# A change to a kernel

A Trainium2 kernel in raw Bass. Each change is traced through the code before it is run; then its result is given, and at the end why.

## The inputs

From the reference program:

~~~python
D_MODEL = 1024
BATCH = 1
SEQ = 256
DEPTH = 1
CHUNK = 64
MIX_WIDTH = D_MODEL
POOL_WIDTH = D_MODEL // 2
POOL_GROUPS = 4
POOL_GROUP_DIM = POOL_WIDTH // POOL_GROUPS
POOL_WINDOWS = (2, 4, 8, 16)
GDN_WIDTH = MIX_WIDTH - POOL_WIDTH
GDN_HEADS = 4
GDN_HEAD_DIM = GDN_WIDTH // GDN_HEADS
CONV_WIDTH = 4
D_FF = 4 * D_MODEL
EPS = 1e-6
IN_WIDTH = POOL_WIDTH + 4 * GDN_WIDTH + 2 * GDN_HEADS
DEPTH_2 = 2
N_MIXERS = 2
N_LAYERS_A = (DEPTH_2 + 1) // 2
N_LAYERS_B = DEPTH_2 // 2
SGU_BLOCK = 128
SGU_WIDTH = 2 * D_MODEL
SGU_GROUPS = 16
SGU_GROUP_DIM = SGU_WIDTH // SGU_GROUPS
RWKV_HEAD_DIM = 64
RWKV_HEADS = D_MODEL // RWKV_HEAD_DIM
DECAY_LORA = 64
AAA_LORA = 64
MV_LORA = 32
GATE_LORA = 128
FFN_HIDDEN = 4 * D_MODEL
RMS_EPS = 1e-6
LN_EPS = 1e-5
GN_EPS = 64e-5
_drawn_inputs = setup_inputs
def setup_inputs(seed=0):
    out = dict(first_inputs(seed))
    for name, value in second_inputs(seed + 1).items():
        if name != "x":
            out[name + "_2"] = value
    return out
def setup_inputs(seed=0):
    import zlib
    import numpy as np
    out = dict(_drawn_inputs(seed))
    spreads = {}
    factors = {'norm_mix': 2.822,
     'gdn_norm': 6.502,
     'norm_mlp': 3.088,
     'sgu_b_in_2': 4.931,
     'sgu_ln_g_2': 3.876,
     'sgu_ln_b_2': 8.0,
     'rwkv_w_lora_a_2': 8.0,
     'rwkv_w_lora_b_2': 8.0,
     'rwkv_a0_2': 5.141,
     'rwkv_ln_g_2': 5.074,
     'rwkv_ln_b_2': 8.0}
    for name, (base, spread) in spreads.items():
        noise = np.random.default_rng([zlib.crc32(name.encode()), seed]).standard_normal(out[name].shape)
        drawn = base * np.exp(spread * noise) if base else spread * noise
        out[name] = __import__('jax').numpy.asarray(drawn.astype(out[name].dtype))
    for name, factor in factors.items():
        out[name] = (out[name] * factor).astype(out[name].dtype)
    return out
~~~

## The kernel

This version passes the check below. Parts that the changes do not touch are left out, as marked.

~~~python
from contextlib import ExitStack
import concourse.bass as bass
import numpy as np
from concourse import mybir
F32 = mybir.dt.float32
F32R = mybir.dt.float32r
ALU = mybir.AluOpType
ACT = mybir.ActivationFunctionType
AX_X = mybir.AxisListType.X
P = 128
T = 256
D = 1024
KT = D // P
CH = T // P
EPS = 1e-6
FF = 4 * D
FCH = FF // 512
# ... lines 18 to 25 left out
UNIT = 2048
# ... lines 27 to 30 left out
U_SGU = U_FFN1 + 4 * FCH
U_SGO = U_SGU + 16
U_FFN2 = U_SGO + 8
U_LORA = U_FFN2 + 4 * FCH
# ... lines 35 to 37 left out
U_END = U_FFN3 + 4 * FCH
# ... lines 39 to 74 left out
class Chain:
    def __init__(self, engine, semaphore):
        self.engine, self.semaphore, self.n = engine, semaphore, 0
    def add(self, instruction):
        instruction.then_inc(self.semaphore, 1)
        self.n += 1
        return self.n
    def settle(self, n=None):
        self.engine.wait_ge(self.semaphore, self.n if n is None else n)
# ... lines 84 to 86 left out
def build_on(ctx, nc, dram, out, last_phase):
    def sb(name, shape, dtype=F32):
        return ctx.enter_context(nc.sbuf_tensor("sb_" + name, shape, dtype))
    def sem(name):
        return ctx.enter_context(nc.semaphore(name))
    PHASES = ["mixer", "ffn1", "sgu", "ffn2", "rwkv", "end"]
    on = {p: PHASES.index(p) <= PHASES.index(last_phase) for p in PHASES}
    n_units = {"mixer": U_FFN1, "ffn1": U_SGU, "sgu": U_FFN2, "ffn2": U_LORA, "rwkv": U_FFN3,
               "end": U_END}[last_phase]
    raw = [sb(f"raw{s}", [P, UNIT]) for s in range(RING)]
    whi = [sb(f"w_high{s}", [P, UNIT], F32R) for s in range(RING)]
    wlo = [sb(f"w_low{s}", [P, UNIT], F32R) for s in range(RING)]
    low_at = nc.sbuf_base - RING * UNIT * 4
    over_low = [nc.alloc_sbuf_tensor_at(f"sb_over_low{s}", [P, UNIT], F32, offset=low_at + 4 * UNIT * s)
                for s in range(RING)]
    x = sb("x", [P, KT, T])
    vec = sb("vectors", [P, NV])
    cm = sb("constants", [P, NCM])
    shared = sb("shared", [P, 3 * UNIT])
# ... lines 106 to 113 stand in the diff
    over_hid = place("over_hidden", 2 * UNIT, [P, UNIT])
    ARENA = 16896
    arena = sb("arena", [P, ARENA])
    arena_at = nc.sbuf_base - 4 * ARENA
    def in_arena(name, start, shape, dtype):
        return nc.alloc_sbuf_tensor_at("sb_" + name, shape, dtype, offset=arena_at + 4 * start)
    banks = ctx.enter_context(nc.psum_tensor("banks", [P, 4096], F32))
    bank = [banks[:, 512 * b:512 * b + 512] for b in range(8)]
    def carve(start, *shape):
# ... lines 123 to 139 left out
    ident, ones = cmat("ident"), sb("ones", [P, P])[:, :]
    f32 = lambda ap: ap.bitcast(F32)
    two = lambda ap: ap.rearrange("p (a b) -> p a b", a=2)
# ... lines 143 to 167 left out
    ss_done = sem("square_sums")
    r_done = sem("scales")
# ... lines 170 to 177 left out
    box_sum = sem("trailing_sums")
    kqn_done, prod_ps = sem("keys_queries_normalised"), sem("products_in_psum")
    tr_ps, tr_done = sem("transposed_in_psum"), sem("transposed")
    pool_sum, pool_ps = sem("pooled"), sem("pool_mixed_in_psum")
    step_ps, step_sb = sem("step_in_psum"), sem("step_taken")
    z_done = sem("gate_z")
    lt_ready = sem("l_transposed")
# ... lines 185 to 191 stand in the diff
    wo_done = sem("mixer_outputs_used")
    stored = sem("stored")
    MX = Buffers()
    MX.pre, MX.pre_v = carve(0, 8, T + 3), carve(14424, 4, T + 3)
    MX.WT, MX.mix = carve(0, 8, P), carve(1040, 4, T)
    MX.pu = carve(2072, 4, T + 16)
    MX.qkv = carve(3160, 12, T)
# ... lines 199 to 218 left out
    MX.D = over_hid[:, 1024:2048]
# ... lines 220 to 237 left out
    FB = Buffers()
    FB.r, FB.h = carve(0, 4, T), carve(1024, 4, T)
    FB.sq = carve(2048, KT, T)
    FB_AT = [14336, 10248, 14336]
    FB.r2, FB.ss = [carve(o, T) for o in FB_AT], [carve(o + T, T) for o in FB_AT]
    FB.t = [[carve(o + 512 + 512 * i, 2, T) for i in range(2)] for o in FB_AT]
    SG = Buffers()
# ... lines 245 to 249 left out
    SG.T = carve(12288, GT, P)
    SG.r = [carve(14336 + T * i, T) for i in range(2)]
    SG.ss = [carve(14848 + T * i, T) for i in range(2)]
# ... lines 253 to 259 left out
    r_sq = sem("relu_squared")
# ... lines 261 to 263 left out
    mask_done, rs_ps, norm_done = sem("spatial_masked"), sem("spatial_row_sums"), sem("normalised")
    g_done, x_folded, rc_ps, u_raw = (sem(n) for n in (
        "gating_norms", "gating_squares_folded", "gating_scales_in_psum", "u_in"))
    FFN_A = [A_FFN1, A_FFN2, A_FFN3]
    FFN_X = [X_MIX, X_SGU, X_RWKV]
    FFN_XO = [X_FFN1, X_FFN2, X_FFN3]
    FFN_G = ["norm_mlp", "norm_ffn_g0", "norm_ffn_g1"]
# ... lines 271 to 276 stand in the diff
    RD = {"sgu": 7, "rwkv": 9, "final": 10}
    la_hi = [in_arena(f"lora_high{i}", 2056 + 4096 * i, [P, KT, 2 * P], F32R) for i in range(2)]
    la_lo = [in_arena(f"lora_low{i}", 4104 + 4096 * i, [P, KT, 2 * P], F32R) for i in range(2)]
    h_hi2, h_lo2 = (in_arena("mixer_input_" + n, o, [P, KT, T + 2], F32R) for n, o in (("high", 14368), ("low", 12296)))
    RW = Buffers()
    RW.H = carve(0, KT, T + 1)
# ... lines 283 to 285 left out
    RW.w0, RW.lb = over_hid[:, 0:D], over_hid[:, D:2 * D]
    RW.g_lb = carve(5128, D)
# ... lines 288 to 293 left out
    RW.LD = carve(12296, CH, D)
# ... lines 295 to 368 left out
    def _(sp):
        def load(u, s, srcs, i=None, i_step=0):
            if i is None:
# ... lines 372 to 380 left out
        def outer(u, view, k):
            s = u % RING
            load(u, s, [(two(raw[s][:, :]), view[:, k:k + 2, :])])
        def mlp(j, after_loop=lambda: None):
# ... lines 385 to 394 left out
            def chunk(i):
                for q in range(4):
# ... lines 397 to 401 left out
                    else:
                        load(u, s, [(two(raw[s][:, :]), down[:, bass.ds(i * 4 + (q - 2) * 2, 2), :])], i, 4)
# ... lines 404 to 406 left out
            with sp.Fori(1 if j == 1 and on["rwkv"] else 0, FCH - 1) as i:
                chunk(i)
            after_loop()
            outer(u0 + 4 * FCH - 2, down, 4 * FCH - 4)
            outer(u0 + 4 * FCH - 1, down, 4 * FCH - 2)
# ... lines 412 to 475 left out
    def _(pool):
        chain = Chain(pool, pool_chain)
# ... lines 478 to 481 left out
        pool.memset(MX.D, 0.0).then_inc(blocks_set, 1)
# ... lines 483 to 521 left out
    def _(act):
        chain = Chain(act, act_chain)
        def high(u, i=None):
# ... lines 525 to 534 left out
            nc.scalar.activation(whi[s][:], raw[s][:], ACT.Copy).then_inc(hi_done, 1)
        def rsqrt_of_sums(dst, ps, n, eps=EPS):
# ... lines 537 to 545 left out
        for k in range(KT):
            act.wait_ge(x_in[k // 4], 16)
            nc.scalar.activation(act_hi[:, k, :], x[:, k, :], ACT.Copy, scale=vcol("norm_mix", k)).then_inc(a_hi, 1)
        def high_half(j, t):
            act.wait_ge(landed[j] if t else half_landed[j], 16)
            nc.scalar.activation(half_of(whi[j], t), half_of(raw[j], t), ACT.Copy).then_inc(hi_done if t else hi_half, 1)
        def x_squares(h):
            hs = slice(4 * h, 4 * h + 4)
            nc.scalar.activation(MX.sq[:, hs, :], x[:, hs, :], ACT.Square).then_inc(x_squared, 1)
# ... lines 555 to 562 left out
        nc.scalar.activation(wab_hi[:], MX.wab[:], ACT.Copy).then_inc(ab_col, 1)
        act.wait_ge(ss_done, 1)
        act.wait_ge(const_set, 1)
        rsqrt_of_sums(MX.rB, bank[7][:, 0:T], D).then_inc(r_done, 1)
        s = MX.s
        def first_tap(i):
            act.wait_ge(proj_out, CONV_UNITS[i] + 1)
            for t in (2 * i, 2 * i + 1):
                pre = MX.pre[:, t, :] if t < 8 else MX.pre_v[:, t - 8, :]
                nc.scalar.activation(MX.qkv[:, t, :], pre[:, 3:T + 3], ACT.Copy, scale=tap_weight(t, 0))\
                    .then_inc(conv_first, 1)
        def silu(i):
# ... lines 575 to 577 left out
            if i < 4:
                act.wait_ge(silu_done, i + 1)
                nc.scalar.activation(MX.sq[:, 2 * i:2 * i + 2, :], kq, ACT.Square).then_inc(sq_done, 1)
        def scale_of(i):
            act.wait_ge(ss_done, 2 + i)
            rsqrt_of_sums(MX.sq[:, 2 * i:2 * i + 2, :], two(bank[4 + i % 2][:]), 1.0).then_inc(r_done, 1)
        eight = lambda ap: ap.rearrange("p (a b) -> p a b", a=8)
        def take_x(n, dst, src):
            act.wait_ge(inv_x_ps, n)
            nc.scalar.activation(dst, eight(src), ACT.Copy).then_inc(inv_x, 1)
# ... lines 588 to 597 left out
        chain.add(nc.scalar.activation(s[5], s[1], ACT.Exp, scale=-1.0))
        chain.add(nc.scalar.activation(s[4][:, 0, :], vcol("a_log", 0, 4), ACT.Exp))
        chain.settle()
        chain.add(nc.scalar.activation(s[2], s[2], ACT.Exp, scale=-1.0))
# ... lines 602 to 617 left out
        for b in range(4):
            rows = slice(32 * b, 32 * b + 32)
            last = nc.scalar.activation(in_blocks(MX.D)[rows, :, 0:8].rearrange("p i n -> p n i"),
                                        MX.LT[rows, :, 32 * b:32 * b + 32], ACT.Copy)
        last.then_inc(mx_diag, 1)
        act.wait_ge(blocks_set, 3)
        for b in range(0, P, 32):
            last = nc.scalar.activation(MX.L4[b:b + 16, :, 16:32], MX.LT[b:b + 16, :, b + 16:b + 32], ACT.Copy)
# ... lines 626 to 633 left out
        for b in (0, 32):
            last = nc.scalar.activation(MX.W6[b:b + 32, :, b:b + 32],
                                        MX.Wc[b:b + 32, :, 0:8].rearrange("p c n -> p n c"), ACT.Copy)
# ... lines 637 to 641 left out
        for b in range(4):
            last = nc.scalar.activation(MX.WT[:, :, 32 * b:32 * b + 32],
                                        MX.E[:, :, 0:8].rearrange("p i n -> p n i"), ACT.Copy,
# ... lines 645 to 647 left out
        nc.scalar.activation(MX.W6[32:64, :, 0:32], eight(bank[5][32:64, T:2 * T]), ACT.Copy).then_inc(inv_w, 1)
# ... lines 649 to 657 left out
        for m in range(CH):
            act.wait_ge(tr_ps, 2 + m)
            nc.scalar.activation(MX.Vt[:, 4 * m:4 * m + 4, :], bank[2 + m][:].rearrange("p (a b) -> p a b", a=4),
                                 ACT.Copy).then_inc(tr_done, 1)
# ... lines 662 to 666 left out
        nc.scalar.activation(MX.S[:], bank[7][:].rearrange("p (a b) -> p a b", a=4), ACT.Copy).then_inc(step_sb, 1)
        high(12)
        for g in range(NPOOL):
# ... lines 670 to 672 left out
            nc.scalar.activation(act_hi[:, g, :], two(bank[2 + g // 2][:])[:, g % 2, :], ACT.Copy,
# ... lines 674 to 677 left out
        for h in range(2):
            act.wait_ge(step_ps, 5 + h)
            nc.scalar.activation(MX.R[:].rearrange("p (a c) b -> p a (c b)", a=4)[:, 2 * h:2 * h + 2, :],
                                 two(bank[h][:]), ACT.Square).then_inc(sq_done, 1)
        high(13)
        for h in range(2):
            act.wait_ge(ss_done, 6 + h)
            rsqrt_of_sums(MX.rko[:, 2 * h:2 * h + 2, :], two(bank[6 + h][:]), P).then_inc(r_done, 1)
        for h in range(NGDN):
            act.wait_ge(step_sb, 5 + h)
            nc.scalar.activation(act_hi[:, 4 + h, :], MX.mix[:, h, :], ACT.Copy).then_inc(a_hi, 1)
        if on["ffn1"]:
            high(U_OUT + 4)
            high(U_OUT + 5)
        def mlp(j):
            u0, xd, h0 = FFN_U[j], FFN_X[j], FFN_H[j]
            for k in range(KT):
# ... lines 695 to 700 left out
                elif k in (0, 4):
                    act.wait_ge(wo_done, k // 4 + 1)
                elif k == 6:
                    act.wait_ge(w_used, u0)
                nc.scalar.activation(act_hi[:, k, :], x[:, k, :], ACT.Copy, scale=vcol(FFN_G[j], k)).then_inc(a_hi, 1)
            if j == 2:
                high(u0 + 1)
# ... lines 708 to 740 stand in the diff
            if j == 1 and on["rwkv"]:
                for i in range(1, FCH - 2):
                    body(i)
                    if i in (2, 3):
                        n = i - 2
                        act.wait_ge(la_scaled, n + 1)
                        nc.scalar.activation(la_hi[n][:], RW.la_sc[n], ACT.Copy).then_inc(la_hi_done, 1)
            else:
                with act.Fori(1, FCH - 2) as i:
                    body(i)
            body(FCH - 2, last=True)
            for s in range(2):
                body_end(s)
        if on["ffn1"]:
            mlp(0)
        if on["sgu"]:
            act.wait_ge(g_done, 1)
            for k in range(KT):
                act.wait_ge(x_done, X_FFN1 + k // 2 + 1)
                nc.scalar.activation(act_hi[:, k, :], x[:, k, :], ACT.Copy, scale=SG.g[:, k:k + 1]).then_inc(a_hi, 1)
            nc.scalar.activation(SG.sq[0][:], x[:], ACT.Square).then_inc(sq_done, 1)
            high(U_SGU + 2)
            for k in range(KT):
                last = nc.scalar.activation(SG.sq[1][:, k, :], x[:, k, :], ACT.Square, scale=vcol("norm_final", k))
            last.then_inc(sq_done, 1)
            high(U_SGU + 3)
            act.wait_ge(ss_done, SS["sgu"] + 1)
            rsqrt_of_sums(SG.r[0], bank[6][:, 0:T], D).then_inc(r_done, 1)
            act.wait_ge(norm_done, 1)
            rsqrt_of_sums(SG.r[1], SG.r[1], D).then_inc(r_done, 1)
# ... lines 771 to 777 left out
            def gated_high(q):
# ... lines 779 to 782 left out
                nc.scalar.activation(hid_hi[:, 2 * s:2 * s + 2, :], SG.y[s][:], ACT.Copy).then_inc(h_hi, 1)
# ... lines 784 to 796 left out
            for q in range(1, 8):
                if q > 1:
                    gated_high(q)
                if q <= 4 or (q <= 6 and on["ffn2"]):
                    high(U_SGO + 3 + q)
        if on["ffn2"]:
            mlp(1)
        if on["rwkv"]:
            for c in range(4):
                act.wait_ge(x_done, X_FFN2 + c + 1)
                for k in (2 * c, 2 * c + 1):
                    nc.scalar.activation(h_hi2[:, k, 1:T + 1], x[:, k, :], ACT.Copy, scale=vcol("norm_mix_g1", k))\
                        .then_inc(a_hi, 1)
                nc.scalar.activation(RW.sq[:, 2 * c:2 * c + 2, :], x[:, 2 * c:2 * c + 2, :], ACT.Square).then_inc(sq_done, 1)
            high(U_RKV + 2)
            act.wait_ge(ss_done, SS["rwkv"] + 1)
            rsqrt_of_sums(RW.rB, bank[6][:, 0:T], D).then_inc(r_done, 1)
            nc.scalar.preload_act_table_set("sigmoid_and_others")
            def mix_part(q, k, xs):
                p = 8 * MIXES[3 + q] + k
                nc.scalar.activation(xs[:, k, :], RW.H[:, k, 1:T + 1], ACT.Copy, scale=RW.omm[:, p:p + 1])\
                    .then_inc(xs_part, 1)
            def mixed_high(q, k, xs):
# ... lines 820 to 824 left out
                nc.scalar.activation(act_hi[:, k, :], xs[:, k, :], ACT.Copy).then_inc(a_hi, 1)
            def take_keys(c):
                act.wait_ge(w_used, U_RKV + c + 1)
                nc.scalar.activation(RW.K[:, 2 * c:2 * c + 2, :], two(bank[c % 2][:]), ACT.Copy).then_inc(k_taken, 1)
            def key_squares(c):
# ... lines 830 to 832 left out
                for t in range(2):
                    k = 2 * c + t
                    last = nc.scalar.activation(RW.a[:, k, :], RW.K[:, k, :], ACT.Square, scale=vcol("k_k", k))
                last.then_inc(ks_done, 1)
            def key_scales(c):
                act.wait_ge(kn_ps, c + 1)
                ks = RW.a[:, 2 * c:2 * c + 2, :]
                chain.add(nc.scalar.activation(ks, two(bank[6 + c % 2][:]), ACT.Relu, bias=epst[:, 4:5]))
# ... lines 841 to 844 left out
            def gate_a(c):
                act.wait_ge(ag_ps, c + 1)
                for t in range(2):
                    k = 2 * c + t
                    last = nc.scalar.activation(RW.A[:, k, :], two(bank[AG_BANKS[c]][:])[:, t, :], ACT.Sigmoid,
                                                bias=vcol("a0", k))
                last.then_inc(ag_done, 1)
            def decays(k):
                act.wait_ge(cum_ps, k + 2)
                b0 = CUM_BANKS[k]
                ps = banks[:, 512 * b0:512 * b0 + 1024].rearrange("p (k n) -> p k n", k=2)[:, :, 0:2 * (P + 1)]\
# ... lines 856 to 859 left out
            def take_values(c):
                act.wait_ge(w_used, U_RKV + 8 + c + 1)
                nc.scalar.activation(RW.V[:, 2 * c:2 * c + 2, :], two(bank[c % 2][:]), ACT.Copy).then_inc(v_taken, 1)
            def values_by_token(c):
                act.wait_ge(vt_ps, c + 1)
                nc.scalar.activation(RW.vtok[:, :, c * 256:c * 256 + 256], two(bank[2 + c][:]), ACT.Copy)\
                    .then_inc(vt_done, 1)
            def diagonals(q):
                act.wait_ge(pair_ps, 2 * q + 2)
                b0 = (4, 6)[q % 2]
                src = banks[:, 512 * b0:512 * b0 + 1024].rearrange("p (a b) -> p a b", a=8)
                for b in range(4):
                    rows = slice(32 * b, 32 * b + 32)
                    last = nc.scalar.activation(RW.DB[rows, :, 8 * q:8 * q + 8].rearrange("p i n -> p n i"),
                                                src[rows, :, 32 * b:32 * b + 32], ACT.Copy)
# ... lines 875 to 934 left out
            def take_x(q, l):
                act.wait_ge(inv_x_ps, XD + 2 * q + l + 1)
                act.wait_ge(inv_d_ps, XD + 2 * q + l - 1)
                if l == 0:
                    nc.scalar.activation(RW.X5[:], eight(bank[0][:, 0:T]), ACT.Copy).then_inc(inv_x, 1)
                else:
                    nc.scalar.activation(RW.X6[64:P, :, :], eight(bank[0][64:P, :]), ACT.Copy).then_inc(inv_x, 1)
            def take_w(q):
                act.wait_ge(inv_d_ps, XD + 2 * q + 1)
                nc.scalar.activation(RW.W6[32:64, :, 0:32], eight(bank[1][32:64, T:2 * T]), ACT.Copy).then_inc(inv_w, 1)
# ... lines 945 to 950 left out
            def spread_w(q):
# ... lines 952 to 957 left out
                nc.scalar.activation(RW.W5[:], w, ACT.Copy).then_inc(wide_w, 1)
                for b in range(2):
                    rows = slice(32 * b, 32 * b + 32)
                    nc.scalar.activation(RW.W6[rows, :, rows], w[rows, :, :], ACT.Copy).then_inc(wide_w, 1)
# ... lines 962 to 968 left out
            def copied(p, name, dst, src):
                act.wait_ge(tail_ps, ps_at(p, name))
                nc.scalar.activation(dst, src, ACT.Copy).then_inc(tail_act, 1)
# ... lines 972 to 983 left out
            def output_high(ks):
                for k in ks:
                    act.wait_ge(out_done, k // 2 + 1)
                    nc.scalar.activation(act_hi[:, k, :], RW.R[:, k, :], ACT.Copy).then_inc(a_hi, 1)
# ... lines 988 to 993 left out
            nc.scalar.activation(RW.L6[0:64, :, :], left[0:64, :, 64:P], ACT.Copy).then_inc(l_masked, 1)
# ... lines 995 to 1026 left out
        if on["end"]:
            mlp(2)
            for c in range(3):
                act.wait_ge(x_done, X_FFN3 + c + 1)
                nc.scalar.activation(FB.sq[:, 2 * c:2 * c + 2, :], x[:, 2 * c:2 * c + 2, :], ACT.Square).then_inc(sq_done, 1)
            act.wait_ge(x_tile, 1)
            nc.scalar.activation(FB.sq[:, 6, :], x[:, 6, :], ACT.Square).then_inc(sq_done, 1)
            act.wait_ge(x_done, X_FFN3 + 4)
            nc.scalar.activation(FB.sq[:, 7, :], x[:, 7, :], ACT.Square).then_inc(sq_done, 1)
            act.wait_ge(ss_done, SS["final"] + 1)
            rsqrt_of_sums(FB.r2[2], bank[6][:, 0:T], D).then_inc(r_done, 1)
    @block.vector
    def _(dve):
        chain = Chain(dve, dve_chain)
        def low(u, i=None):
            s = u % RING
            dve.wait_ge(hi_done, u + 1 if i is None else i * 4 + (u + 1))
# ... lines 1044 to 1073 left out
        def take_pre(i):
# ... lines 1075 to 1077 left out
            nc.vector.tensor_tensor(pre[:, :, 3:T + 3], two(bank[j % 2][:]), rB2, ALU.mult).then_inc(proj_out, 1)
# ... lines 1079 to 1180 left out
        chain.add(nc.vector.transpose(MX.B, MX.D))
# ... lines 1182 to 1260 left out
        for g in range(NPOOL):
            dve.wait_ge(a_hi, A_OUT + 2 * (g // 2) + 2)
            nc.vector.scalar_tensor_tensor(act_lo[:, g, :], two(bank[2 + g // 2][:])[:, g % 2, :], vcol("pool_scale", g),
                                           f32(act_hi[:, g, :]), ALU.mult, ALU.subtract).then_inc(a_lo, 1)
# ... lines 1265 to 1269 left out
        for h in range(4):
            dve.wait_ge(r_done, 6 + h // 2)
            chain.add(nc.vector.scalar_tensor_tensor(MX.mix[:, h, :], two(bank[h // 2][:])[:, h % 2, :],
# ... lines 1273 to 1275 left out
        for h in range(NGDN):
            dve.wait_ge(a_hi, A_OUT + 4 + h + 1)
            nc.vector.tensor_tensor(act_lo[:, 4 + h, :], MX.mix[:, h, :], f32(act_hi[:, 4 + h, :]), ALU.subtract)\
                .then_inc(a_lo, 1)
        def mlp_low(j, c):
            for k in (2 * c, 2 * c + 1):
                dve.wait_ge(x_done, FFN_X[j] + c + 1)
                dve.wait_ge(a_hi, FFN_A[j] + k + 1)
                nc.vector.scalar_tensor_tensor(act_lo[:, k, :], x[:, k, :], vcol(FFN_G[j], k), f32(act_hi[:, k, :]),
                                               ALU.mult, ALU.subtract).then_inc(a_lo, 1)
        def residual(c, bk, done, count):
            dve.wait_ge(done, count + c + 1)
            xs = x[:, 2 * c:2 * c + 2, :]
            nc.vector.tensor_tensor(xs, xs, two(bank[bk][:]), ALU.add).then_inc(x_done, 1)
        if on["ffn1"]:
            low(U_OUT + 4)
        for c in range(4):
            residual(c, OUT_BANKS[c], w_used, U_OUT)
            if c and on["ffn1"]:
                mlp_low(0, c - 1)
        if on["ffn1"]:
# ... lines 1297 to 1303 left out
        def gating_low(c):
            for k in (2 * c, 2 * c + 1):
                dve.wait_ge(x_done, X_FFN1 + c + 1)
                dve.wait_ge(a_hi, A_SGU + k + 1)
                nc.vector.scalar_tensor_tensor(act_lo[:, k, :], x[:, k, :], SG.g[:, k:k + 1], f32(act_hi[:, k, :]),
# ... lines 1309 to 1319 left out
        def mlp(j, after_sum=lambda c: None):
            u0, h0 = FFN_U[j], FFN_H[j]
            low(u0 + 2)
            low(u0 + 3)
            dve.wait_ge(sq_done, SQ[("ffn1", "ffn2", "ffn3")[j]] + 1)
            halved(FB.sq, FB.ss[j]).then_inc(sq_folded, 1)
            low(u0 + 4)
            low(u0 + 5)
# ... lines 1328 to 1335 stand in the diff
                    dve.wait_ge(r_sq, i * 2 + (16 * j + s + 1))
# ... lines 1337 to 1352 stand in the diff
                        n = i - 3
                        dve.wait_ge(la_hi_done, n + 1)
# ... lines 1355 to 1366 stand in the diff
            for c in range(4 if j < 2 else 3):
                accumulated(FFN_ACC[j], c, u0 + 4 * FCH)
                t = FB.t[j][c % 2]
                if c >= 2:
                    dve.wait_ge(x_done, FFN_XO[j] + c - 1)
                chain.add(nc.vector.tensor_tensor(t, two(bank[2 + c][:]), over(FB.r2[j], 2), ALU.mult))
# ... lines 1373 to 1376 left out
            if j == 2:
                accumulated(FFN_ACC[j], 3, u0 + 4 * FCH)
                t = FB.t[j][1]
                dve.wait_ge(x_done, FFN_XO[j] + 2)
                for i in range(2):
                    chain.add(nc.vector.tensor_tensor(t[:, i, :], two(bank[5][:])[:, i, :], FB.r2[j], ALU.mult))
# ... lines 1383 to 1404 left out
        if on["ffn1"]:
            mlp(0, lambda c: gating_low(c - 1) if c and on["sgu"] else None)
        if on["sgu"]:
            gating_low(3)
            r1, r2 = SG.r
            def fold(v):
                dve.wait_ge(sq_done, SQ["sgu"] + v + 1)
                halved(SG.sq[v], SG.ss[v]).then_inc(x_folded, 1)
# ... lines 1413 to 1417 left out
            dve.wait_ge(ss_done, SS["sgu"] + 2)
            chain.add(nc.vector.tensor_tensor(r2, r1, r1, ALU.mult))
            chain.settle()
            nc.vector.tensor_tensor(r2, r2, bank[7][:, 0:T], ALU.mult).then_inc(norm_done, 1)
            dve.wait_ge(r_done, RD["sgu"] + 2)
            nc.vector.tensor_tensor(r2, r2, r1, ALU.mult).then_inc(norm_done, 1)
# ... lines 1424 to 1439 left out
            for g in range(4):
# ... lines 1441 to 1447 left out
                cs = slice(g * 512, g * 512 + 512)
                for m in range(CH):
                    nc.vector.scalar_tensor_tensor(SG.V[:, m, cs], bank[2 * (g % 2) + m][:], SG.rc[:, m:m + 1],
                                                   SG.bv[:, cs], ALU.mult, ALU.add).then_inc(v_raw, 1)
# ... lines 1452 to 1466 left out
            def gate(q):
                s = q % 2
                dve.wait_ge(sp_ps, q + 1)
                if q >= 2:
                    dve.wait_ge(h_hi, H_SGU + q - 1)
                for t in range(2):
                    g = 2 * q + t
                    chain.add(nc.vector.scalar_tensor_tensor(
                        two(SG.y[s][:, t, :]), two(two(bank[6 + s][:])[:, t, :]), vcol("sgu_ln_g", g),
# ... lines 1476 to 1479 left out
                dve.wait_ge(h_hi, H_SGU + q + 1)
                dve.wait_ge(y_done, q + 1)
                nc.vector.tensor_tensor(hid_lo[:, 2 * s:2 * s + 2, :], SG.y[s][:], f32(hid_hi[:, 2 * s:2 * s + 2, :]),
                                        ALU.subtract).then_inc(h_lo, 1)
            for c in range(8):
                dve.wait_ge(w_used, U_SGU + 8 + c + 1)
                nc.vector.tensor_tensor(SG.U[:, 2 * c:2 * c + 2, :], two(bank[c % 2][:]), over(r2, 2), ALU.mult)\
# ... lines 1487 to 1504 left out
            for q in range(1, 7):
# ... lines 1506 to 1509 left out
                if q <= 4 or on["ffn2"]:
                    low(U_SGO + 3 + q)
            for c in range(4):
                accumulated(ACC_SGU, c, U_FFN2)
                xs = x[:, 2 * c:2 * c + 2, :]
                nc.vector.tensor_tensor(xs, xs, two(bank[2 + c][:]), ALU.add).then_inc(x_done, 1)
# ... lines 1516 to 1521 left out
        if on["rwkv"]:
# ... lines 1523 to 1555 left out
            def keys(c):
                cs = slice(2 * c, 2 * c + 2)
# ... lines 1558 to 1571 left out
                nc.vector.scalar_tensor_tensor(av, av, -1.0, RW.PC[:, cs, :, 0:P], ALU.mult, ALU.mult)                    .then_inc(a_ready, 1)
# ... lines 1573 to 1582 left out
            def bonus(q):
# ... lines 1584 to 1586 left out
                nc.vector.tensor_tensor(v, v, two(BONUS_BANK(q)[:]), ALU.mult).then_inc(bon_done, 1)
# ... lines 1588 to 1606 left out
            for n in range(4):
                dve.wait_ge(yw_ps, n + 1)
                cs = slice((n % 2) * 512, (n % 2) * 512 + 512)
                nc.vector.tensor_tensor(RW.LD[:, n // 2, cs], bank[2 + n][:], RW.w0[:, cs], ALU.add).then_inc(yw_sum, 1)
# ... lines 1611 to 1707 left out
            def gate(p):
                dve.wait_ge(yt_ps, p + 1)
                cs = slice(2 * p, 2 * p + 2)
# ... lines 1711 to 1717 left out
                nc.vector.tensor_tensor(RW.R[:, cs, :], RW.R[:, cs, :], two(TAIL(p)[0][:]), ALU.mult).then_inc(out_done, 1)
# ... lines 1719 to 1793 left out
        if on["end"]:
# ... lines 1795 to 1800 left out
            for a, b in OUT_TILES:
                xs = x[:, a:b, :]
                nc.vector.tensor_tensor(xs, xs, over(FB.r2[2], b - a), ALU.mult).then_inc(x_done, 1)
    @block.tensor
    def _(pe):
        def split_matmul(dst, l_hi, l_lo, r_hi, r_lo, start, stop, **kw):
            nc.tensor.matmul(dst, l_lo, r_hi, start=start, stop=False, **kw)
            nc.tensor.matmul(dst, l_hi, r_lo, start=False, stop=False, **kw)
            return nc.tensor.matmul(dst, l_hi, r_hi, start=False, stop=stop, **kw)
        def project(u, b, a0=None):
# ... lines 1811 to 1813 left out
            for t in range(2):
                for k in range(KT):
                    if t == 0 and a0 is not None:
                        pe.wait_ge(a_lo, a0 + k + 1)
                    cs = slice(t * P, t * P + P)
# ... lines 1819 to 1822 left out
        def quarter(u, b, n):
# ... lines 1824 to 1828 left out
            cs = slice(t * P, t * P + P)
# ... lines 1830 to 1834 left out
        def project_by_tile(u, b, tile_used, a0=None):
# ... lines 1836 to 1838 left out
            for k in range(KT):
                for t in range(2):
                    cs = slice(t * P, t * P + P)
                    ins = split_matmul(bank[b][:, t * T:t * T + T], h[:, k, cs], l[:, k, cs], act_hi[:, k, :],
                                       act_lo[:, k, :], start=k == 0 and t == 0, stop=k == KT - 1,
                                       skip_group_check=True)
                ins.then_inc(tile_used if k < KT - 1 else w_used, 1)
        def project_low_last(u, b, a0):
# ... lines 1847 to 1850 left out
            for k, cs, dst, t in parts:
                pe.wait_ge(a_hi, a0 + k + 1)
                nc.tensor.matmul(dst, l[:, k, cs], act_hi[:, k, :], start=k == 0 and t == 0, stop=False,
                                 skip_group_check=True)
                nc.tensor.matmul(dst, h[:, k, cs], act_hi[:, k, :], start=False, stop=False, skip_group_check=True)
            for k, cs, dst, t in parts:
                pe.wait_ge(a_lo, a0 + k + 1)
                ins = nc.tensor.matmul(dst, h[:, k, cs], act_lo[:, k, :], start=False, stop=k == KT - 1,
                                       skip_group_check=True)
# ... lines 1860 to 1872 left out
        def first(j):
            h, l = (w[j][:, :].rearrange("p (k n) -> p k n", k=KT) for w in (whi, wlo))
            for t in range(2):
                cs = slice(t * P, t * P + P)
# ... lines 1877 to 1891 left out
        def input_squares():
            pe.wait_ge(const_set, 1)
            pe.wait_ge(sq_done, 1)
            sum_squares(MX.sq, 2, bank[7][:, 0:T]).then_inc(ss_done, 1)
# ... lines 1896 to 1914 left out
        def norms(i):
# ... lines 1916 to 1919 left out
            last.then_inc(ss_done, 1)
# ... lines 1921 to 2037 left out
        hp = lambda h: slice(h * P, h * P + P)
# ... lines 2039 to 2084 left out
        def mixed_out(c, ks, done=None):
# ... lines 2086 to 2088 left out
            for k in ks:
                pe.wait_ge(a_lo, A_OUT + k + 1)
                for t in range(2):
                    cs = slice(t * P, t * P + P)
                    ins = split_matmul(bank[OUT_BANKS[c]][:, t * T:t * T + T], h[:, k, cs], l[:, k, cs],
                                       act_hi[:, k, :], act_lo[:, k, :], start=k == 0 and t == 0, stop=k == KT - 1, skip_group_check=True)
# ... lines 2095 to 2099 left out
        for c in range(4):
            mixed_out(c, range(4))
            if c < 2:
                pe.wait_ge(sq_done, 6 + c)
                for t in range(2):
                    last = nc.tensor.matmul(bank[6 + c][:, t * T:t * T + T], ones, Rq[:, 2 * c + t, :], start=True,
                                            stop=True)
# ... lines 2107 to 2119 stand in the diff
                                       skip_group_check=True)
                if last and n % 2 and n < KT - 1:
                    ins.then_inc(acc_ps, 1)
            ins.then_inc(w_used, 1)
        def mlp(j):
            u0, h0, a0 = FFN_U[j], FFN_H[j], FFN_A[j]
            def up(u, s, i=None, first=False):
                q = u % RING
# ... lines 2128 to 2151 stand in the diff
            with pe.Fori(1, FCH - 1) as i:
                body(i)
            for s in range(2):
                pe.wait_ge(h_lo, h0 + 2 * FCH - 2 + s + 1)
                accumulate(u0 + 4 * FCH - 2 + s, s, last=s == 1)
        if on["ffn1"]:
            mlp(0)
        if on["sgu"]:
            def row_sums(q):
# ... lines 2161 to 2164 left out
                nc.tensor.matmul(bank[4 + q % 2][:], ones, SG.ws[:, 4 * q:4 * q + 4, :].rearrange("p a b -> p (a b)"),
                                 start=True, stop=True).then_inc(rs_ps, 1)
            def square_sum(v):
                pe.wait_ge(x_folded, v + 1)
                nc.tensor.matmul(bank[6 + v][:, 0:T], ones, SG.ss[v], start=True, stop=True).then_inc(ss_done, 1)
            def scales_by_token():
                pe.wait_ge(norm_done, 2)
                for m in range(CH):
                    last = nc.tensor.matmul(bank[7][:, T + m:T + m + 1], SG.r[1][0:1, m * P:m * P + P], ones[0:1, 0:1],
                                            start=True, stop=True)
                last.then_inc(rc_ps, 1)
            for c in range(8):
# ... lines 2177 to 2182 left out
                for m in range(CH):
                    ms = slice(m * P, m * P + P)
                    for j in range(4):
# ... lines 2186 to 2188 left out
                        ins = split_matmul(bank[2 * (g % 2) + m][:], act_hi[:, k, ms], act_lo[:, k, ms], h[:, j, :],
# ... lines 2190 to 2223 left out
            for q in range(8):
                pe.wait_ge(h_lo, H_SGU + q + 1)
                accumulate(U_SGO + q, q % 2, first=q == 0, last=q == 7)
                if q + 2 < 8:
                    spatial(q + 2)
        if on["ffn2"]:
            mlp(1)
        if on["rwkv"]:
            def input_sums(c):
                pe.wait_ge(sq_done, SQ["rwkv"] + c + 1)
                for k in (2 * c, 2 * c + 1):
                    ins = nc.tensor.matmul(bank[6][:, 0:T], ones, RW.sq[:, k, :], start=k == 0, stop=k == KT - 1)
                return ins
            def small_products(k):
                pe.wait_ge(a_lo, A_RWKV + k + 1)
                for b in range(2):
                    ns = slice(b * P, b * P + P)
                    split_matmul(bank[2 + b][:, 0:T], la_hi[0][:, k, ns], la_lo[0][:, k, ns], h_hi2[:, k, 1:T + 1],
                                 h_lo2[:, k, 1:T + 1], start=k == 0, stop=k == KT - 1, skip_group_check=True)
                    ins = split_matmul(bank[2 + b][:, T:2 * T], la_hi[1][:, k, ns], la_lo[1][:, k, ns], h_hi2[:, k, 0:T],
                                       h_lo2[:, k, 0:T], start=False, stop=k == KT - 1, skip_group_check=True)
# ... lines 2245 to 2252 left out
            input_sums(3).then_inc(ss_done, 1)
# ... lines 2254 to 2558 left out
            def project_out(c, ks):
# ... lines 2560 to 2562 left out
                for t in range(2):
                    for k in ks:
                        pe.wait_ge(a_lo, A_WO + k + 1)
                        cs = slice(t * P, t * P + P)
                        ins = split_matmul(bank[c][:, t * T:t * T + T], h[:, k, cs], l[:, k, cs], act_hi[:, k, :],
                                           act_lo[:, k, :], start=k == 0 and t == 0, stop=k == KT - 1,
                                           skip_group_check=True)
# ... lines 2570 to 2593 left out
        if on["end"]:
# ... lines 2595 to 2598 left out
            ins.then_inc(ss_done, 1)
# ... lines 2600 to 2640 left out
~~~

## The check

Each version is built for the chip and then run in the instruction-level simulator with its race detector on. The run must end, and the outputs must be finite and agree with the reference within bounds. A version can fail by a data race, a semaphore race, a deadlock, NaN or inf, wrong values, a read of memory that it has not written, or a refusal by the build. The simulator fills memory that was never written with NaN and refuses most reads of bytes that still belong to an earlier tile. The race detector takes semaphore waits and drains, with what follows from them, as order. Queue order serves between TensorE's matmuls and transposes, except in the row-tile case below; on another engine it does not order a compute instruction's write after an earlier compute instruction's read, whatever the distance. It also counts as data races, when nothing orders them, two engines on one PSUM bank and 32-partition quadrant, reads included; two matmuls from different row tiles of one tiling mode into one bank and quadrant; and two Pool instructions in which different Q7 cores both read or both write the same 16 partitions, the cores being counted from each operand's start partition. A wait on an engine's compute instruction covers its earlier compute instructions. Most reads of SBUF or PSUM bytes last written under another tensor's name are refused, padding included.

## Change 1, to the kernel above

~~~diff
--- before.py
+++ after.py
@@ -106,8 +106,8 @@
     at = nc.sbuf_base - 3 * UNIT * 4
     def place(name, offset, shape, dtype=F32):
         return nc.alloc_sbuf_tensor_at("sb_" + name, shape, dtype, offset=at + 4 * offset)
-    act_hi = place("act_high", 0, [P, KT, T], F32R)
-    act_lo = place("act_low", UNIT, [P, KT, T], F32R)
+    act_parts = place("act_parts", 0, [P, 2, KT, T], F32R)
+    act_hi, act_lo = act_parts[:, 0], act_parts[:, 1]
     hid_hi = place("hidden_high", 2 * UNIT, [P, 4, T], F32R)
     hid_lo = place("hidden_low", 2 * UNIT + 4 * T, [P, 4, T], F32R)
     over_act = place("over_act", 0, [P, 2 * UNIT])
@@ -185,7 +185,8 @@
     inv_lt, inv_x_ps, inv_x, inv_d_ps = (sem(n) for n in (
         "inv_level", "inv_x_psum", "inv_x", "inv_d_psum"))
     inv_wt, inv_t_ps, inv_w = sem("inv_wt"), sem("inv_t_psum"), sem("inv_w")
-    up_ps, relu_done, h_hi, h_lo = sem("up_in_psum"), sem("relu"), sem("hidden_hi"), sem("hidden_lo")
+    up_copied, up_taken, h_hi, h_lo = sem("up_copied"), sem("up_taken"), sem("hidden_hi"), sem("hidden_lo")
+    scale_taken = sem("token_scale_taken")
     acc_ps = sem("accumulated")
     out_used = sem("output_activation_used")
     sq_folded = sem("squares_folded")
@@ -271,6 +272,8 @@
     FFN_H = [0, 24, 40]
     H_SGU = 16
     FFN_ACC = [0, 6, 9]
+    UP_BANKS = [0, 6]
+    up_halves = [banks[:, 512 * b:512 * b + 1024].rearrange("p (t h n) -> p t h n", t=2, h=2) for b in UP_BANKS]
     ACC_SGU = 3
     SS = {"mixer": 0, "ffn1": 7, "sgu": 8, "ffn2": 10, "rwkv": 11, "ffn3": 12, "final": 13}
     SQ = {"mixer": 0, "ffn1": 7, "sgu": 8, "ffn2": 10, "rwkv": 11, "ffn3": 15, "final": 16}
@@ -708,33 +711,33 @@
             high(u0 + 2)
             nc.scalar.activation(FB.sq[:], x[:], ACT.Square).then_inc(sq_done, 1)
             high(u0 + 3)
-            def relu(i, s):
+            def copy_half(i, s):
                 act.wait_ge(w_used, i * 4 + (u0 - 2 + s + 1))
                 act.wait_ge(h_lo, i * 2 + (h0 - 2 + s + 1))
-                nc.scalar.activation(FB.r[:, 2 * s:2 * s + 2, :], two(bank[s][:]), ACT.Relu).then_inc(relu_done, 1)
-            def square(i, s):
-                act.wait_ge(relu_done, i * 2 + (16 * j + s + 1))
+                nc.scalar.activation(FB.r[:, 2 * s:2 * s + 2, :], up_halves[s][:, :, 1, :], ACT.Copy).then_inc(up_copied, 1)
+            def hidden_high(i, s):
+                act.wait_ge(r_sq, i * 2 + (16 * j + s + 1))
                 if not (type(i) is int and i == 0):
                     act.wait_ge(w_used, i * 4 + (u0 + s + 1))
-                nc.scalar.activation(hid_hi[:, 2 * s:2 * s + 2, :], FB.r[:, 2 * s:2 * s + 2, :], ACT.Square)\
+                nc.scalar.activation(hid_hi[:, 2 * s:2 * s + 2, :], FB.h[:, 2 * s:2 * s + 2, :], ACT.Copy)\
                     .then_inc(h_hi, 1)
             for s in range(2):
                 act.wait_ge(w_used, u0 + s + 1)
-                nc.scalar.activation(FB.r[:, 2 * s:2 * s + 2, :], two(bank[s][:]), ACT.Relu).then_inc(relu_done, 1)
+                nc.scalar.activation(FB.r[:, 2 * s:2 * s + 2, :], up_halves[s][:, :, 1, :], ACT.Copy).then_inc(up_copied, 1)
             high(u0 + 4)
             high(u0 + 5)
             def body(i, last=False):
                 for s in range(2):
-                    square(i, s)
+                    hidden_high(i, s)
                 high(u0 + 6, i)
                 high(u0 + 7, i)
                 for s in range(2):
-                    relu(i + 1, s)
+                    copy_half(i + 1, s)
                 if not last:
                     high(u0 + 8, i)
                     high(u0 + 9, i)
             def body_end(s):
-                square(FCH - 1, s)
+                hidden_high(FCH - 1, s)
                 if u0 + 4 * FCH < n_units:
                     high(u0 + 4 * FCH + s)
             body(0)
@@ -1328,8 +1331,14 @@
             def hidden(i, then=lambda s: None):
                 for s in range(2):
                     hs = slice(2 * s, 2 * s + 2)
-                    dve.wait_ge(relu_done, i * 2 + (16 * j + s + 1))
-                    nc.vector.tensor_tensor(FB.h[:, hs, :], FB.r[:, hs, :], FB.r[:, hs, :], ALU.mult).then_inc(r_sq, 1)
+                    dve.wait_ge(up_copied, i * 2 + (16 * j + s + 1))
+                    nc.vector.tensor_tensor(FB.r[:, hs, :], FB.r[:, hs, :], up_halves[s][:, :, 0, :], ALU.add)\
+                        .then_inc(up_taken, 1)
+                for s in range(2):
+                    hs = slice(2 * s, 2 * s + 2)
+                    dve.wait_ge(up_taken, i * 2 + (16 * j + s + 1))
+                    nc.vector.scalar_tensor_tensor(FB.h[:, hs, :], FB.r[:, hs, :], 0.0, FB.r[:, hs, :], ALU.max,
+                                                   ALU.mult).then_inc(r_sq, 1)
                 for s in range(2):
                     hs = slice(2 * s, 2 * s + 2)
                     dve.wait_ge(h_hi, i * 2 + (h0 + s + 1))
@@ -1337,16 +1346,24 @@
                     nc.vector.tensor_tensor(hid_lo[:, hs, :], FB.h[:, hs, :], f32(hid_hi[:, hs, :]), ALU.subtract)\
                         .then_inc(h_lo, 1)
                     then(s)
-            def body(i, last):
+            def token_scale():
+                dve.wait_ge(ss_done, SS[("ffn1", "ffn2", "ffn3")[j]] + 1)
+                nc.vector.tensor_scalar(FB.r2[j], bank[5][:, 0:T], 1.0 / D, EPS, ALU.mult, ALU.add)\
+                    .then_inc(scale_taken, 1)
+                dve.wait_ge(scale_taken, j + 1)
+                chain.add(nc.vector.reciprocal(FB.r2[j], FB.r2[j]))
+            def body(i, last, first=False):
                 hidden(i)
                 low(u0 + 6, i)
+                if first:
+                    token_scale()
                 low(u0 + 7, i)
                 if not last:
                     low(u0 + 8, i)
                     low(u0 + 9, i)
             if j == 1 and on["rwkv"]:
                 for i in range(FCH - 2):
-                    body(i, False)
+                    body(i, False, first=i == 0)
                     if i in (1, 2):
                         scale_lora(i - 1)
                     elif i in (3, 4):
@@ -1355,12 +1372,9 @@
                         nc.vector.tensor_tensor(la_lo[n][:], RW.la_sc[n], f32(la_hi[n][:]), ALU.subtract)\
                             .then_inc(la_lo_done, 1)
             else:
-                with dve.Fori(0, FCH - 2) as i:
+                body(0, False, first=True)
+                with dve.Fori(1, FCH - 2) as i:
                     body(i, False)
-            dve.wait_ge(ss_done, SS[("ffn1", "ffn2", "ffn3")[j]] + 1)
-            chain.add(nc.vector.tensor_scalar(FB.r2[j], bank[6][:, 0:T], 1.0 / D, EPS, ALU.mult, ALU.add))
-            chain.settle()
-            chain.add(nc.vector.reciprocal(FB.r2[j], FB.r2[j]))
             body(FCH - 2, True)
             hidden(FCH - 1, lambda s: low(u0 + 4 * FCH + s) if u0 + 4 * FCH < n_units else None)
             chain.settle()
@@ -2107,13 +2121,15 @@
                 last.then_inc(ss_done, 1)
         for c in range(4):
             mixed_out(c, range(4, KT))
-        def accumulate(u, s, i=None, first=False, last=False):
+        def accumulate(u, s, i=None, first=False, last=False, scales=None):
             q = u % RING
             h, l = two(whi[q][:, :]), two(wlo[q][:, :])
             pe.wait_ge(lo_done, u + 1 if i is None else i * 4 + (u + 1))
             for n in range(KT):
                 cs = slice(n * P, n * P + P)
                 dst = bank[2 + n // 2][:, (n % 2) * T:(n % 2) * T + T]
+                if n == 6 and scales is not None:
+                    pe.wait_ge(scale_taken, scales)
                 for k in range(2):
                     ins = split_matmul(dst, h[:, k, cs], l[:, k, cs], hid_hi[:, 2 * s + k, :], hid_lo[:, 2 * s + k, :],
                                        start=first and k == 0 and n % 2 == 0, stop=last and k == 1,
@@ -2128,24 +2144,26 @@
                 h, l = (w[q][:, :].rearrange("p (k n) -> p k n", k=KT) for w in (whi, wlo))
                 pe.wait_ge(lo_done, u + 1 if i is None else i * 4 + (u + 1))
                 if i is not None:
-                    pe.wait_ge(relu_done, i * 2 + (16 * j + s + 1))
+                    pe.wait_ge(up_taken, i * 2 + (16 * j + s + 1))
                 for t in range(2):
                     for k in range(KT):
                         if first and t == 0 and s == 0:
                             pe.wait_ge(a_lo, a0 + k + 1)
-                        cs = slice(t * P, t * P + P)
-                        ins = split_matmul(bank[s][:, t * T:t * T + T], h[:, k, cs], l[:, k, cs], act_hi[:, k, :],
-                                           act_lo[:, k, :], start=k == 0, stop=k == KT - 1)
+                        cs, dst = slice(t * P, t * P + P), bank[UP_BANKS[s] + t]
+                        nc.tensor.matmul(two(dst[:]), h[:, k, cs], act_parts[:, :, k, :], start=k == 0,
+                                         stop=False, skip_group_check=True)
+                        ins = nc.tensor.matmul(dst[:, T:2 * T], l[:, k, cs], act_hi[:, k, :], start=False,
+                                               stop=k == KT - 1, skip_group_check=True)
                 ins.then_inc(w_used, 1)
             def body(i, first=False):
                 for s in range(2):
                     up(u0 + 2 + s, s, i)
                 if first:
                     pe.wait_ge(sq_folded, j + 1)
-                    nc.tensor.matmul(bank[6][:, 0:T], ones, FB.ss[j], start=True, stop=True).then_inc(ss_done, 1)
+                    nc.tensor.matmul(bank[5][:, 0:T], ones, FB.ss[j], start=True, stop=True).then_inc(ss_done, 1)
                 for s in range(2):
                     pe.wait_ge(h_lo, i * 2 + (h0 + s + 1))
-                    accumulate(u0 + 4 + s, s, i, first=first and s == 0)
+                    accumulate(u0 + 4 + s, s, i, first=first and s == 0, scales=j + 1 if first and s == 0 else None)
             up(u0, 0, first=True)
             up(u0 + 1, 1)
             body(0, first=True)
~~~

### Trace

**1. Hunks.**
- H1: `act_hi`, `act_lo` become views of one tensor `act_parts` [P,2,KT,T], same bytes 0..2·UNIT of `shared`.
- H2: `up_ps`, `relu_done` removed; `up_copied`, `up_taken`, `scale_taken` added.
- H3: `UP_BANKS = [0, 6]`; `up_halves[0]` is banks 0-1, `up_halves[1]` banks 6-7, viewed (t, h, n).
- H4 (ACT): `copy_half` copies half h=1 into `FB.r`; `hidden_high` waits `r_sq`, copies `FB.h` to `hid_hi`.
- H5 (DVE): add of half h=0 into `FB.r` (`up_taken`), then max·mult into `FB.h` (`r_sq`); `token_scale` reads bank 5.
- H6 (DVE): body 0 peeled, `token_scale` after `low(u0+6)`; the late bank 6 read removed.
- H7 (PE): `accumulate` waits `scale_taken` at n == 6.
- H8 (PE): `up` waits `up_taken`, writes `bank[UP_BANKS[s]+t]` with two matmuls; the square sum moves to bank 5.

**2. Arithmetic.** `two(dst[:])` is [P,2,256] and the moving operand `act_parts[:, :, k, :]` has 512 columns: one bank. Half 0 receives h·hi; half 1 receives h·lo and l·hi. The sum equals the three terms of `split_matmul`. The k = 0 matmul has `start=True` and writes all 512 columns, so every later matmul adds. In `up_halves`, index t steps 512 (one bank) and h steps 256, matching. max(r,0)·r = relu(r)². The DVE add has one PSUM input. The operand step of 2048 elements fits 16 bits.

**3. H1 names.** Offsets are unchanged. All writes through either view carry the name `act_parts`, and `up` waits `a_lo ≥ a0+k+1` for all eight k before its first read. `a_lo` follows `a_hi` through `mlp_low`, so both halves are written under that name.

**4. ACT and DVE on one bank.** ACT reads half 1 and increments `up_copied`; DVE waits `up_copied ≥ 2i+16j+s+1` before reading half 0. With j=0, i=0: values 1, 2. ACT makes 2 + 2·7 = 16 copies per MLP, matching 16j. ACT's next read follows PE's rewrite, which follows `up_taken`. Sequential.

**5. PE rewriting the up banks.** PE `body(i)` writes chunk i+1 after `up_taken ≥ 2i+16j+s+1`: i=0 needs 1, 2; i=3 needs 7, 8; i=6 needs 13, 14. These are DVE's adds of chunk i, which followed ACT's copy. The race on s=1's banks 6-7 closes at this wait.

**6. `FB.r` and `FB.h`.** `copy_half(i+1)` waits `h_lo ≥ 2(i+1)+h0-2+s+1`, the subtract of chunk i. A wait covers earlier DVE instructions, so the add and the max·mult reads are done. The max·mult waits `up_taken`, covering the same-engine read. Does the write of `FB.h` for chunk i+1 race ACT's read of `FB.h` for chunk i? It follows `up_taken`, then `up_copied` of a copy issued after `hidden_high(i)`, which the wait covers. The same chain passes through `h_lo(i)`, ordering it after DVE's own earlier read. Closed.

**7. `hid_hi`.** `hidden_high(i,s)` waits `w_used ≥ 4i+u0+s+1`. PE counts: u0+1, u0+2 (ups), u0+3, u0+4 (ups of body 0), u0+5, u0+6 (accumulates of chunk 0). For i=1: u0+5+s, the accumulate that reads those slots. Unchanged and exact.

**8. Bank 5.** The square sum is written after `sq_folded ≥ j+1`. DVE issues `halved` after its residual reads of the earlier phase, so those are covered. `token_scale` waits `ss_done`; PE's first write of `bank[2 + 6//2]` = bank 5 at n=6 waits `scale_taken ≥ j+1`, and has `start` true (first, k=0, n even), clearing the bank's bits; n=7 then overwrites. `scale_taken` rises once per MLP: 1, 2, 3. The reciprocal waits on it; `chain.settle()` precedes the use of `FB.r2`. ACT reads of bank 5 in the rwkv tail lie in lines left out.

**9. Deadlock at n=6?** PE stands in `accumulate(u0+4)` with `w_used` = u0+4. DVE must pass `hidden(0)` and `low(u0+6)`, needing `hi_done ≥ u0+7`. ACT order: `high(u0+4)`, `high(u0+5)`, `hidden_high(0,·)` (needs `r_sq`, no `w_used` wait at i=0), `high(u0+6)`. This reuses the slot of unit u0+6−RING. RING and the waits in `high`/`low` are left out. The printed order bounds RING: calls use `i*4` with a fixed slot `u % RING`, so RING divides 4; slots `u0..u0+3` make RING = 4 likely. Then slot reuse needs unit u0+2 consumed, `w_used ≥ u0+3`, met at u0+4. `low(u0+7)` would need u0+4, also met. The load of u0+6 needs only raw slot u0+2 free. No cycle on these counts.

**10. DVE order in `hidden`.** Both adds now come before either square. Add s=1 needs `up_copied` of s=1, issued by ACT right after s=0 with waits `w_used` and `h_lo` of the previous chunk only. PE's `up(s=1)` for chunk i+1 needs `up_taken(i)`. `hidden_high(i)` waits `r_sq`, which needs copies issued earlier on ACT. No cycle. The last chunk, i=7, j=2: `r_sq` 47, 48, reached.

**11. First `up` of each MLP into new banks.** `up(u0,0)` now writes bank 1 at t=1, and `up(u0+1,1)` writes banks 6, 7, with no `up_taken` wait (i is None). Their order comes from `a_lo ≥ a0+8` and `lo_done`.
- j=0: banks 6-7 were read by ACT `rsqrt_of_sums(MX.rko…)`, before ACT's `a_hi` copies. `residual` reads `bank[OUT_BANKS[c]]`; `mlp_low(0,c)` waits `x_done` and tile k=7 comes after residual 3, so `a_lo ≥ a0+8` covers all four. That wait is passed inside t=0 of s=0, before bank 1, 6 or 7 is touched. Bank 0 timing is as before.
- j=1: DVE's `gate` reads `bank[6+s]` before the SGU residuals, which precede `mlp_low(1,·)` through its `x_done` wait. Covered.
- j=2: `project_out` uses `bank[c]`, residuals again covered by `a_lo`; earlier ACT reads precede ACT's `a_hi` copies, which `a_lo` follows.

**12. Later users of banks 6-7 and 0-1.** The last chunk's adds now read them late in the MLP. SGU `square_sum` waits `x_folded`, rwkv `input_sums` waits `sq_done` after `x_done`, the final sum likewise; all follow `hidden(7)` on DVE. `project` into banks 0-1 follows `a_lo`. `row_sums` uses banks 4-5 only; its waits are left out, as are any PE writes between MLPs that are not printed. The printed `spatial(q + 2)` calls come after the SGU projections.

**13. Removed names.** `relu_done` is replaced at all five printed uses; `up_ps` has no printed use. Semaphore count rises by one. ACT writing an F32R `hid_hi` from F32 by Copy matches `gated_high`, and DVE's subtract reads the rounded value after `h_hi`.

**14. Weighing.** No fault shown. The riskiest new access is the DVE read of bank 5 just before PE's accumulation into it, closed by `pe.wait_ge(scale_taken, scales)`; next is the first write to banks 6-7, closed by the `a_lo` wait. Residual risk lies in the unprinted ring waits and the 512-column F32R operand. The forecast is a pass.

Verdict before the run: it passes the check (chance of passing: 77 in 100).

### Result

The version passed the check. It also gave the right result on a Trainium2 chip.

## Why change 1 passed

A near version read memory that it had not written, or went out of bounds:

~~~text
RuntimeError: Attempt to read data for sbuf tensor sb_act_parts_57 (id: 30) accessed memory that's potentially conflicting with
  - sb_act_high_53 (line 108, 
~~~

From that version to this one:

~~~diff
--- before.py
+++ after.py
@@ -107,9 +107,8 @@
     def place(name, offset, shape, dtype=F32):
         return nc.alloc_sbuf_tensor_at("sb_" + name, shape, dtype, offset=at + 4 * offset)
-    act_hi = place("act_high", 0, [P, KT, T], F32R)
-    act_lo = place("act_low", UNIT, [P, KT, T], F32R)
+    act_parts = place("act_parts", 0, [P, 2, KT, T], F32R)
+    act_hi, act_lo = act_parts[:, 0], act_parts[:, 1]
     hid_hi = place("hidden_high", 2 * UNIT, [P, 4, T], F32R)
     hid_lo = place("hidden_low", 2 * UNIT + 4 * T, [P, 4, T], F32R)
-    act_parts = place("act_parts", 0, [P, 2, KT, T], F32R)
     over_act = place("over_act", 0, [P, 2 * UNIT])
     over_hid = place("over_hidden", 2 * UNIT, [P, UNIT])
~~~

The easiest place to break is the new moving operand of the up projection: `nc.tensor.matmul(two(dst[:]), h[:, k, cs], act_parts[:, :, k, :], ...)` reads both activation halves, 2 × 256 = 512 columns, under one tensor name. The deciding rule comes from the check's description: most reads of SBUF bytes last written under another tensor's name are refused. The line `act_hi, act_lo = act_parts[:, 0], act_parts[:, 1]` satisfies it. ScalarE's copies into `act_hi` and VectorE's subtracts into `act_lo` are then writes to `act_parts`, and `pe.wait_ge(a_lo, a0 + k + 1)` orders them before the read.

The near version placed `act_high` at offset 0, `act_low` at `UNIT`, and `act_parts` as a third tensor over the same bytes. Its message names that pair: a read of `sb_act_parts_57` conflicting with `sb_act_high_53`. The printed message names no instruction; the reader is likely the first such matmul in `up`. The original kernel also had separate tensors there, but `split_matmul` read each under the name it was written with. The refused bytes held the right values, so that version would likely compute correctly on a chip (not run).

The other main new risks close at `pe.wait_ge(up_taken, i * 2 + (16 * j + s + 1))`, at `pe.wait_ge(scale_taken, scales)` and, for each MLP's first writes to banks 1, 6 and 7, which have no `up_taken` wait, at the same `a_lo` wait. This version also gave the right result on the chip.

The trace in hindsight. Step 3 decided it: all writes through either view carry the name `act_parts`, the point on which the near version failed. Step 14 did not rank it among the riskiest accesses. No step's conclusion is shown false, but two say too much: step 3 has `up` wait for all eight k before its first read, while the code waits for each k only just before that k's first matmul, and step 9 calls the waits in `low` left out, while its wait on `hi_done` is printed. Steps 9, 11 and 12, and the end of step 8, rested partly on left-out lines: RING = 4 in step 9 was inferred, the waits in `high`, and any in `low` beyond its `hi_done` wait, are not printed, and step 11 assumed where `mlp_low` falls for k = 7 and for j = 1, 2. The pass settles the open doubts for the check: no cycle at n == 6, no race on banks 5 to 7, and the build accepts the 512-column F32R operand, which the chip run confirms.

To carry over. When a change adds a wider tensor over bytes that existing tensors occupy so that one instruction can read them together, check that the writers write under the new name, for example by making the old names views of it; the check refuses most reads under a different name.
